# A change to a kernel

A Trainium2 kernel in raw Bass. Each change is traced through the code before it is run; then its result is given, and at the end why.

## The inputs

From the reference program:

~~~python
D_MODEL = 1024
BATCH = 1
SEQ = 1024
DEPTH = 1
HEAD_DIM = 64
N_Q_HEADS = 8
N_KV_HEADS = 2
GROUP = N_Q_HEADS // N_KV_HEADS
ATTN_WIDTH = N_Q_HEADS * HEAD_DIM
KV_WIDTH = N_KV_HEADS * HEAD_DIM
WINDOW = 128
BLOCK = 128
ROPE_THETA = 10000.0
LRU_WIDTH = D_MODEL // 2
LRU_HEADS = 8
LRU_BLOCK = LRU_WIDTH // LRU_HEADS
LRU_C = 8.0
CONV_WIDTH = 4
N_EXPERTS = 32
TOP_K = 4
D_EXPERT = D_MODEL
SWIGLU_LIMIT = 7.0
SWIGLU_ALPHA = 1.702
MOE_CHUNK = 128
NORM_EPS = 1e-6
NEG_INF = -1e30
IN_SPLITS = (ATTN_WIDTH, KV_WIDTH, KV_WIDTH, LRU_WIDTH, LRU_WIDTH, D_MODEL, D_MODEL)
IN_WIDTH = sum(IN_SPLITS)
kernel_name = "hybrid_swa_sink_rglru_moe_block"
_drawn_inputs = setup_inputs
def setup_inputs(seed: int = 0) -> dict:
    key = jax.random.key(seed)
    ks = jax.random.split(key, 24)
    f32 = jnp.float32
    nrm = lambda k, shape, scale: jax.random.normal(k, shape, f32) * scale
    a0 = jax.random.uniform(ks[9], (DEPTH, LRU_WIDTH), f32, 0.9, 0.999)
    s0 = a0 ** (1.0 / LRU_C)
    lru_lambda = jnp.log(s0) - jnp.log1p(-s0)
    return {
        "x": nrm(ks[0], (BATCH, SEQ, D_MODEL), 1.0),
        "positions": jnp.broadcast_to(jnp.arange(SEQ, dtype=jnp.int32), (BATCH, SEQ)),
        "norm_mix_g": 1.0 + nrm(ks[1], (DEPTH, D_MODEL), 0.02),
        "w_in": nrm(ks[2], (DEPTH, D_MODEL, IN_WIDTH), D_MODEL ** -0.5),
        "conv_w": nrm(ks[3], (DEPTH, CONV_WIDTH, LRU_WIDTH), CONV_WIDTH ** -0.5),
        "conv_b": nrm(ks[4], (DEPTH, LRU_WIDTH), 0.01),
        "w_rg": nrm(ks[5], (DEPTH, LRU_HEADS, LRU_BLOCK, LRU_BLOCK), LRU_BLOCK ** -0.5),
        "b_rg": nrm(ks[6], (DEPTH, LRU_WIDTH), 0.01),
        "w_ig": nrm(ks[7], (DEPTH, LRU_HEADS, LRU_BLOCK, LRU_BLOCK), LRU_BLOCK ** -0.5),
        "b_ig": nrm(ks[8], (DEPTH, LRU_WIDTH), 0.01),
        "lru_lambda": lru_lambda,
        "attn_sinks": nrm(ks[10], (DEPTH, N_Q_HEADS), 0.5),
        "w_attn_o": nrm(ks[11], (DEPTH, ATTN_WIDTH, D_MODEL), ATTN_WIDTH ** -0.5),
        "w_lru_o": nrm(ks[12], (DEPTH, LRU_WIDTH, D_MODEL), LRU_WIDTH ** -0.5),
        "w_out": nrm(ks[13], (DEPTH, D_MODEL, D_MODEL), D_MODEL ** -0.5),
        "norm_ffn_g": 1.0 + nrm(ks[14], (DEPTH, D_MODEL), 0.02),
        "w_router": nrm(ks[15], (DEPTH, D_MODEL, N_EXPERTS), D_MODEL ** -0.5),
        "b_router": nrm(ks[16], (DEPTH, N_EXPERTS), 0.01),
        "w_gate_up": nrm(ks[17], (DEPTH, N_EXPERTS, D_MODEL, 2 * D_EXPERT), D_MODEL ** -0.5),
        "b_gate_up": nrm(ks[18], (DEPTH, N_EXPERTS, 2 * D_EXPERT), 0.01),
        "w_down": nrm(ks[19], (DEPTH, N_EXPERTS, D_EXPERT, D_MODEL), D_EXPERT ** -0.5),
        "b_down": nrm(ks[20], (DEPTH, N_EXPERTS, D_MODEL), 0.01),
        "norm_final_g": 1.0 + nrm(ks[21], (D_MODEL,), 0.02),
    }
def setup_inputs(seed=0):
    import zlib
    import numpy as np
    out = dict(_drawn_inputs(seed))
    spreads = {}
    factors = {'b_rg': 22.093,
     'b_ig': 7.015,
     'attn_sinks': 8.0,
     'b_gate_up': 8.0,
     'b_down': 8.0,
     'norm_final_g': 7.556}
    for name, (base, spread) in spreads.items():
        noise = np.random.default_rng([zlib.crc32(name.encode()), seed]).standard_normal(out[name].shape)
        drawn = base * np.exp(spread * noise) if base else spread * noise
        out[name] = __import__('jax').numpy.asarray(drawn.astype(out[name].dtype))
    for name, factor in factors.items():
        out[name] = (out[name] * factor).astype(out[name].dtype)
    return out
~~~

## The kernel

This version passes the check below. Parts that the changes do not touch are left out, as marked.

~~~python
import concourse.bass as bass
from concourse import mybir
from contextlib import ExitStack
import math
SEQ, D = 1024, 1024
P = 128
NT = SEQ // P
KD = D // P
HALF = 512
N_Q, N_KV, HD = 8, 2, 64
GROUP = N_Q // N_KV
QW, KVW, LW = N_Q * HD, N_KV * HD, D // 2
LM = LW // P
CONV = 4
NE, TOPK = 32, 4
# ... lines 16 to 18 left out
NU = 6
SLOTS = 8
# ... lines 21 to 23 left out
UNIT = KD * HALF
SHIFT = 4
SUBS = 24
NBUF = 4
# ... lines 28 to 47 left out
def hybrid_decoder_block(nc, x, positions, norm_mix_g, w_in, conv_w, conv_b, w_rg, b_rg, w_ig, b_ig,
# ... lines 49 to 69 left out
    with ctx:
# ... lines 71 to 75 left out
        def sub_unit(n):
            if n < 16:
                return n // 4, 2 * (n % 4)
            return 4 + (n - 16) // 2 % 2, 4 * ((n - 16) // 4) + 2 * (n % 2)
# ... lines 80 to 94 left out
        w_hi = over("w_hi", [P, NBUF, 2 * HALF], at_ring, 2 * UNIT)
        w_lo = over("w_lo", [P, NBUF, 2 * HALF], at_ring, 3 * UNIT)
# ... lines 97 to 102 left out
        def f32r_view(name, slot_, shape):
            return nc.alloc_sbuf_tensor_at(name, [P] + shape, f32r, offset=at_ring + 4 * int(slot_ * UNIT))
# ... lines 105 to 122 left out
        merged = unit_view(region_m[:, 0:KD * SEQ], KD)
# ... lines 124 to 132 left out
        place = [ring[:, (i + SHIFT) % SLOTS * UNIT:((i + SHIFT) % SLOTS + 1) * UNIT] for i in range(NU)]
# ... lines 134 to 159 left out
        g_hi = [over(f"g_hi{n}", [P, 2 * P], at_m, 7 * SEQ + n * 2 * P)[:] for n in range(2)]
        o_hi, o_lo = pieces("o_hi", OBUF, HALF), pieces("o_lo", OBUF, HALF)
        ow_hi = pieces("ow_hi", 2 * GROUP, P)
        bstage = half_slot(4, 2)[:, 0:3 * D]
# ... lines 164 to 170 stand in the diff
        h2T, gffn = take(D), take(D)
        logit = take(NT * NE).rearrange("p (t e) -> p t e", t=NT)
# ... lines 173 to 191 left out
        mask_b = scratch(NE * NT // 2).bitcast(bf16).rearrange("p (t e) -> p t e", t=NT)
        oh4 = scratch(NT * TOPK * NE).rearrange("p (t k e) -> p t k e", t=NT, k=TOPK)
        at_slot = scratch(NT * NE).rearrange("p (t e) -> p t e", t=NT)
# ... lines 195 to 207 left out
        ones_b, tri_b = sb("ones_b", [P, P], bf16), sb("tri_b", [P, P], bf16)
        iota_e = sb("iota_e", [P, NE])
# ... lines 210 to 229 left out
        psum = ctx.enter_context(nc.psum_tensor("psum", [P, 8 * HALF], f32))
        def bank(n, count=1):
            return psum[:, n * HALF:(n + count) * HALF]
# ... lines 233 to 251 left out
        gate_mm, sgate_done, merged_done = (sem(n) for n in ("gate_mm", "sgate_done", "merged_done"))
        gate_hi, gate_lo, o_hi_done, o_lo_done, ow_hi_done, o_mm = (
            sem(n) for n in ("gate_hi", "gate_lo", "o_hi_done", "o_lo_done", "ow_hi_done", "o_mm"))
        wo_hi_done, wo_lo_done, m_hi_done, m_lo_done = (sem(n) for n in ("wo_hi_done", "wo_lo_done", "m_hi_done", "m_lo_done"))
        columns_done, columns_mm = sem("columns_done"), sem("columns_mm")
        bias_in, bias_done, filled = sem("bias_in"), sem("bias_done"), sem("filled")
        wo_mm, x2_done, h2_done, h2T_mm, h2T_done, logit_mm, logit_done = (
            sem(n) for n in ("wo_mm", "x2_done", "h2_done", "h2T_mm", "h2T_done", "logit_mm", "logit_done"))
        xb_in, acc_out, h2_out = ([sem(f"{n}{q}") for q in range(2)] for n in ("xb_in", "acc_out", "h2_out"))
        gffn_in = sem("gffn_in")
        gexp_in, gexp_done, mask_done, rank_mm, slot_done, entry_built, scattered, count_mm, table_done = (
            sem(n) for n in ("gexp_in", "gexp_done", "mask_done", "rank_mm", "slot_done", "entry_built", "scattered",
                             "count_mm", "table_done"))
        w_arrived = [sem(f"w_arrived{i}") for i in range(NU)]
        first_built, first_meta = sem("first_built"), sem("first_meta")
        rank_read, rowsT_mm, rowsT_done, meta_in, tmeta_in, add_at_done = (
            sem(n) for n in ("rank_read", "rowsT_mm", "rowsT_done", "meta_in", "tmeta_in", "add_at_done"))
        rows_in, trows_in = sem("rows_in"), sem("trows_in")
        hi_done, lo_done, sub_mm, rows_lo_done, act_lo_done = (
            sem(n) for n in ("hi_done", "lo_done", "sub_mm", "rows_lo_done", "act_lo_done"))
# ... lines 272 to 292 left out
        def _(sp):
# ... lines 294 to 331 left out
            for j in range(2, KD):
                sp.wait_ge(gate_mm, KD * (j - 1))
                gates(j)
            sp.wait_ge(gate_mm, KD * KD - KD // 2)
            sp.dma_start(wo_sb[0], w_out_v[:, :, 0:HALF]).then_inc(wo_in[0], 16)
            sp.wait_ge(gate_mm, KD * KD)
            sp.dma_start(wo_sb[1], w_out_v[:, :, HALF:D]).then_inc(wo_in[1], 16)
            sp.wait_ge(o_mm, 16 * KD)
            def unit(i, e):
                col = (0, D, HALF, D + HALF, 0, HALF)[i]
                src = wgu_v if i < 4 else wdn_v
                s_ = src[:, e, :, col:col + HALF] if isinstance(e, int) else (
                    src[:, ds(e, 1), :, col:col + HALF].rearrange("p a k n -> p (a k) n"))
                sp.dma_start(wu[i], s_).then_inc(w_arrived[i], 16)
            sp.wait_ge(xb_in[0], 16)
# ... lines 347 to 352 stand in the diff
                sp.wait_ge(acc_out[q], 16 * (NT // 2))
                sp.wait_ge(h2_out[q], 16 * (NT // 2))
            for i in range(2):
                unit(i, 0)
            sp.wait_ge(rows_in, 16)
# ... lines 358 to 388 left out
        def _(pe):
            mm = nc.tensor.matmul
# ... lines 391 to 403 left out
            def branch(n):
# ... lines 405 to 408 left out
                if kind in ("r", "i"):
                    if kind == "r" and th == 0:
                        pe.wait_ge(conv_done, m + 1)
                    mm(bank(4 + n % 4), bd[:, "ri".index(kind), m, :], xc[:, m, toks], start=True, stop=True).then_inc(branch_mm, 1)
# ... lines 413 to 432 left out
            def project_kv(b, ks):
                if b >= 1 and ks[0] == 0:
                    pe.wait_ge(rope_k_done, b)
                    pe.wait_ge(v_done, b)
                toks = slice(b * P, (b + 1) * P)
                for k in ks:
                    if b == 0:
                        pe.wait_ge(in_lo_done, 2 * KD + k + 1)
                    h_, l_ = hT_hi[:, k, toks], hT_lo[:, k, toks]
                    last = three(bank(1)[:, 0:2 * KVW], h_, l_, wkv_hi[:, k, :], wkv_lo[:, k, :], k == 0, k == KD - 1)
                if ks[-1] == KD - 1:
                    last.then_inc(kv_mm, 1)
# ... lines 445 to 466 left out
            def scores(b):
                pe.wait_ge(qkT_done, 2 * (b + 1))
                if b >= 1:
                    pe.wait_ge(score_read, 2 * b)
                if b >= 2:
                    pe.wait_ge(oT_done, b - 1)
                keys = [(0, 2, b % 4)] if b % 4 < 3 else [(0, 1, 3), (1, 1, 0)]
                for h in range(GROUP):
                    for at_, width, slot_ in keys:
                        for g in range(N_KV):
                            rows = slice(64 * g, 64 * g + 64)
                            c = h * 2 * P + at_ * P
                            last = mm(bank(2 + 2 * g, 2)[:, c:c + width * P], qT[rows, h, :],
                                      kT[rows, slot_ * P:(slot_ + width) * P], start=True, stop=True)
                last.then_inc(score_mm, 1)
# ... lines 482 to 509 left out
            def gate_piece(n):
# ... lines 511 to 516 left out
                for q in range(2):
                    if j >= 1 and k == 0:
                        pe.wait_ge(sgate_done, 4 * j - 2 + 2 * q)
                    cols = slice(q * P, (q + 1) * P)
                    for th in range(2):
                        mm(gate_bank(th, q), hi[:, cols], hT_hi[:, k, th * HALF:(th + 1) * HALF], start=first, stop=False)
                    for th in range(2):
                        mm(gate_bank(th, q), hi[:, cols], hT_lo[:, k, th * HALF:(th + 1) * HALF], start=False, stop=False)
                    for th in range(2):
                        last = mm(gate_bank(th, q), lo[:, cols], hT_hi[:, k, th * HALF:(th + 1) * HALF], start=False, stop=final)
# ... lines 527 to 532 stand in the diff
                project_q(s, range(4, 6))
                if s >= 2:
# ... lines 535 to 549 stand in the diff
            gate_piece(1)
            gate_piece(2)
# ... lines 552 to 560 left out
            def out_pieces(j, lo_, hi_):
                for p_ in range(16 * j + lo_, 16 * j + hi_):
# ... lines 563 to 566 left out
                    if p_ == 16 * j and j >= 1:
                        pe.wait_ge(merged_done, 2 * j)
                    pe.wait_ge(o_lo_done, p_ + 1)
# ... lines 570 to 572 left out
            for j in range(KD):
# ... lines 574 to 577 left out
                done = LEAD
                for k in range(KD):
# ... lines 580 to 586 stand in the diff
                    pe.wait_ge(h2T_done, 2 * t - 1)
                for k in range(KD):
                    last = tr(bank(4, 2)[:, k * P:(k + 1) * P], h2[t % 2][:, k * P:(k + 1) * P], ident[:])
                last.then_inc(h2T_mm, 1)
            def router_mm(t):
# ... lines 592 to 594 left out
                for k in range(KD):
                    q = k % QUART
                    last = mm(bank(6)[NE * q:NE * (q + 1), 0:P], wrt[:, k, :], h2T[:, k * P:(k + 1) * P],
                              start=(k < QUART), stop=(k >= QUART))
                last.then_inc(logit_mm, 1)
            def router_sum(t):
                pe.wait_ge(h2T_done, 2 * t + 2)
# ... lines 602 to 630 stand in the diff
                if 2 <= t < NT + 2:
                    router_sum(t - 2)
# ... lines 633 to 647 left out
            def rows_turn():
                for k in range(KD):
                    last = tr(bank(6, 2)[:, k * P:(k + 1) * P], rows_g[:, k * P:(k + 1) * P], ident[:])
                last.then_inc(rowsT_mm, 1)
            pe.sem_inc(sub_mm, NBUF)
            pe.sem_inc(tgate_mm)
# ... lines 654 to 665 stand in the diff
            BIAS_COL = (0, D, HALF, D + HALF, 2 * D, 2 * D + HALF)
            with pe.Fori(0, MAXS // GROUP_STEPS) as group:
                with pe.If(group * GROUP_STEPS < total):
                    with pe.Fori(0, GROUP_STEPS) as nth:
                        j = group * (GROUP_STEPS) + nth
                        with pe.If(j < total):
# ... lines 672 to 675 left out
                            def piece(n):
                                i, k0 = sub_unit(n)
# ... lines 678 to 681 left out
                                pe.wait_ge(hi_done, j * SUBS + n + 1)
                                for q in range(2):
                                    ks = slice((k0 + q) * P, (k0 + q + 1) * P)
# ... lines 685 to 687 left out
                                pe.wait_ge(lo_done, j * SUBS + n + 1)
# ... lines 689 to 705 left out
                            for n in range(SUBS):
# ... lines 707 to 722 left out
                                if n == NEXT_ROWS_AT:
                                    with pe.If(more > 0):
                                        wait_reg(pe, rows_in, j * 16 + 32)
# ... lines 726 to 750 left out
        def _(act):
# ... lines 752 to 809 left out
            for m in range(LM):
                act.wait_ge(om_done, m + 1)
                act.activation(xr[:, m, 3:3 + SEQ], xr[:, m, 3:3 + SEQ], ACT.Sqrt, scale=-1.0).then_inc(sqrt_done, 1)
# ... lines 813 to 824 left out
            def gate_high(n):
# ... lines 826 to 828 left out
                if n >= 2:
                    act.wait_ge(gate_mm, n - 1)
                act.activation(g_hi[n % 2], g_sb[j % 2][:, k, :], ACT.Copy, scale=gmix[:, k:k + 1]).then_inc(gate_hi, 1)
            def qkT_out(b):
# ... lines 833 to 835 left out
                act.activation(qT, bank(6), ACT.Copy).then_inc(qkT_done, 1)
                act.activation(kT[:, (b + 1) % 4 * P:((b + 1) % 4 + 1) * P], bank(7)[:, 0:P], ACT.Copy).then_inc(qkT_done, 1)
            def pT_out(b, g):
# ... lines 839 to 841 left out
                act.activation(pT[g], bank(6, 2), ACT.Copy).then_inc(pT_done, 1)
# ... lines 843 to 850 left out
            def oT_out(b):
# ... lines 852 to 854 left out
                act.activation(oT[:, :, b * P:(b + 1) * P], value_bank(b).rearrange("p (h q) -> p h q", h=GROUP),
                               ACT.Copy).then_inc(oT_done, 1)
# ... lines 857 to 878 left out
            def weight_high(r):
# ... lines 880 to 884 left out
                act.activation(ow_hi[r % 8], (wao_sb, wlo_sb)[q][:, k, j * P:(j + 1) * P], ACT.Copy).then_inc(ow_hi_done, 1)
            def out_high(p_):
                r, th = p_ // 2, p_ % 2
                k, q = r // 2 % 4, r % 2
                if p_ == 0:
                    act.wait_ge(oT_done, NT)
                if p_ >= OBUF:
                    act.wait_ge(o_mm, p_ - OBUF + 1)
                act.activation(o_hi[p_ % OBUF], (oT, lruT)[q][:, k, th * HALF:(th + 1) * HALF], ACT.Copy).then_inc(o_hi_done, 1)
            def sigmoids(j):
                act.wait_ge(gate_mm, KD * (j + 1))
                if j >= 1:
                    act.wait_ge(merged_done, 2 * j)
                for q in range(2):
                    for th in range(2):
# ... lines 900 to 905 stand in the diff
            for r in range(1, 8):
                weight_high(r)
            for p_ in range(OBUF):
                out_high(p_)
            for j in range(KD):
                last = j == KD - 1
                if not last:
# ... lines 913 to 919 stand in the diff
                for p_ in range(4, 7):
                    out_high(16 * j + p_)
# ... lines 922 to 931 left out
            def h2T_out(t):
# ... lines 933 to 935 left out
                act.activation(h2T, bank(4, 2), ACT.Copy).then_inc(h2T_done, 1)
            def part_out(t):
                act.wait_ge(logit_mm, 2 * t + 1)
                act.activation(part, bank(6)[:, 0:P], ACT.Copy).then_inc(h2T_done, 1)
            def wo_high(q):
                half = q // 4
                if q % 4 == 0:
                    act.wait_ge(wo_in[half], 16)
                    act.wait_ge(gate_mm, (KD * KD - KD // 2, KD * KD)[half])
                cols = slice((q % 4) * D, (q % 4 + 1) * D)
# ... lines 946 to 963 stand in the diff
                if t >= 2:
                    part_out(t - 2)
                act.wait_ge(x2_done, t + 1)
# ... lines 967 to 969 left out
                act.activation(h2[t % 2], xb[t % 2], ACT.Square, accum_out=ssq[:, 1, t:t + 1]).then_inc(ssq_done, 1)
                act.wait_ge(ssq_done, NT + t + 1)
                act.activation(rms[:, 1, t:t + 1], ssq[:, 1, t:t + 1], ACT.Sqrt, bias=eps[:], scale=1.0 / D).then_inc(rms_done, 1)
                if t + 2 < NT:
# ... lines 974 to 986 stand in the diff
            def rowsT_out():
                act.activation(rows_hi[:], bank(6, 2), ACT.Copy).then_inc(rowsT_done, 1)
            def high(n, j):
                i, k0 = sub_unit(n)
                if k0 == 0:
                    wait_reg(act, w_arrived[i], j * 16 + 16)
                act.wait_ge(sub_mm, j * SUBS + n + 1)
                act.activation(w_hi[:, n % NBUF, :], place[i][:, k0 * HALF:(k0 + 2) * HALF], ACT.Copy).then_inc(hi_done, 1)
# ... lines 995 to 1003 left out
            with act.Fori(0, MAXS // GROUP_STEPS) as group:
                with act.If(group * GROUP_STEPS < total):
                    with act.Fori(0, GROUP_STEPS // 2) as nth:
                        pair = group * (GROUP_STEPS // 2) + nth
                        for u in range(2):
                            j = pair * 2 + u
                            with act.If(j < total):
# ... lines 1011 to 1014 left out
                                def actT_out(half):
                                    act.wait_ge(actT_mm, j * 2 + half + 1)
                                    act.activation(act_hi[:, half * HALF:(half + 1) * HALF], bank(2 * half), ACT.Copy).then_inc(actT_done, 1)
# ... lines 1018 to 1021 left out
                                for n in range(NBUF, SUBS):
# ... lines 1023 to 1031 left out
                                    if n == 17:
                                        with act.If(tail > 0):
                                            wait_reg(act, trowsT_mm, before + 1)
                                            act.activation(rowsT_tail, bank(7)[:, 0:KD * TAIL], ACT.Copy).then_inc(trowsT_done, 1)
# ... lines 1036 to 1039 left out
                                with act.If(tail > 0):
                                    wait_reg(act, tactT_mm, before + 1)
                                    act.activation(actT_tail, bank(3)[:, 0:2 * P], ACT.Copy).then_inc(tactT_done, 1)
# ... lines 1043 to 1067 left out
        def _(pool):
# ... lines 1069 to 1097 left out
            g.memset(ones_b[:], 1.0).then_inc(small_built, 1)
# ... lines 1099 to 1124 left out
            pool.wait_ge(merged_done, 2 * KD)
            g.dma_start(gffn, norm_ffn_g[0][None, :].to_broadcast([P, D])).then_inc(gffn_in, 16)
            for t in range(2):
                g.dma_start(xb[t], x_t[t]).then_inc(xb_in[t], 16)
# ... lines 1129 to 1134 left out
            def scatter(t):
                pool.wait_ge(slot_done, t + 1)
                for k in range(TOPK):
                    g.indirect_dma_start(out=slot_tab, out_offset=bass.IndirectOffsetOnAxis(ap=slot_i[:, t, k:k + 1], axis=0),
                                         in_=entry[:, t, k, :], in_offset=None, bounds_check=NE * SEQ - 1,
                                         oob_is_err=False).then_inc(scattered, 16)
            pool.wait_ge(entry_built, 3)
            pool.wait_ge(filled, 16 * (NE * SEQ // (P * FILL)))
            for t in range(NT):
                pool.wait_ge(x2_done, t + 1)
                g.dma_start(acc_t[t], xb[t % 2]).then_inc(acc_out[t % 2], 16)
                pool.wait_ge(h2_done, t + 1)
                g.dma_start(h2_t[t], h2[t % 2]).then_inc(h2_out[t % 2], 16)
# ... lines 1148 to 1156 stand in the diff
            chunks = slot_tab[0:NE * SEQ].rearrange("(c s) w -> c s w", s=P)
            quarters = slot_tab[P:].rearrange("(c s) w -> c s w", s=TAIL)
            def gather(u):
                g.indirect_dma_start(out=rows_g, out_offset=None, in_=h2_rows,
                                     in_offset=bass.IndirectOffsetOnAxis(ap=meta[:, u, 0:1], axis=0),
                                     bounds_check=SEQ - 1, oob_is_err=False).then_inc(rows_in, 16)
            def tail_rows(u, e, c):
                for q in range(QUART):
                    g.dma_start(meta_t[TAIL * q:TAIL * (q + 1), u, :],
                                quarters[ds(e * (SEQ // TAIL) + c * QUART, 1)].rearrange("a s w -> (a s) w")).then_inc(tmeta_in, 16)
            def tail_gather(u, nth):
                wait_reg(pool, tmeta_in, nth * (16 * QUART) + 16 * QUART)
                g.tensor_tensor(out=add_at[:, u:u + 1], in0=meta_t[:, u, 2:3], in1=quart[:], op=ALU.add).then_inc(add_at_done, 1)
                g.indirect_dma_start(out=rows_tg[0:TAIL], out_offset=None, in_=h2_rows,
                                     in_offset=bass.IndirectOffsetOnAxis(ap=meta_t[0:TAIL, u, 0:1], axis=0),
# ... lines 1172 to 1177 stand in the diff
            for half in (slice(0, HALF), slice(HALF, 3 * QC), slice(3 * QC, D)):
                signal = tadded if half.start == 3 * QC else added
# ... lines 1180 to 1187 left out
            with pool.Fori(0, MAXS // GROUP_STEPS) as group:
                with pool.If(group * GROUP_STEPS < total):
                    with pool.Fori(0, GROUP_STEPS // 2) as nth:
                        pair = group * (GROUP_STEPS // 2) + nth
                        for u in range(2):
                            j = pair * 2 + u
                            with pool.If(j < total):
# ... lines 1195 to 1198 left out
                                with pool.If(more > 0):
                                    g.dma_start(meta[:, 1 - u, :], chunks[ds(e_next * (SEQ // P) + c_next, 1)].rearrange("a s w -> (a s) w")).then_inc(meta_in, 16)
# ... lines 1201 to 1211 left out
                                g.indirect_dma_start(out=acc_rows, out_offset=bass.IndirectOffsetOnAxis(ap=meta[:, u, 0:1], axis=0),
                                                     in_=yrow[u], in_offset=None, bounds_check=SEQ - 1, oob_is_err=False,
                                                     compute_op=ALU.add).then_inc(added, 16)
                                with pool.If(tail > 0):
                                    wait_reg(pool, add_at_done, before + 1)
                                    wait_reg(pool, ty_done, before + 2)
                                    g.indirect_dma_start(out=acc_rows.rearrange("t (q c) -> (t q) c", q=QUART),
                                                         out_offset=bass.IndirectOffsetOnAxis(ap=add_at[:, u:u + 1], axis=0),
                                                         in_=yrow_t, in_offset=None, bounds_check=SEQ * QUART - 1, oob_is_err=False,
                                                         compute_op=ALU.add).then_inc(tadded, 16)
# ... lines 1222 to 1224 left out
        def _(dve):
# ... lines 1226 to 1238 left out
            def hT_low(t):
                dve.wait_ge(hT_hi_done, t + 1)
                v.tensor_tensor(out=hT_lo[:, :, t * P:(t + 1) * P], in0=bank(2 * (t % 2), 2).rearrange("p (k n) -> p k n", k=KD),
                                in1=hT_hi[:, :, t * P:(t + 1) * P].bitcast(f32), op=ALU.subtract).then_inc(hT_lo_done, 1)
            in_at = [0]
            def in_low(dst, src, hi):
                for k in range(KD):
                    in_at[0] += 1
                    dve.wait_ge(in_hi_done, in_at[0])
                    v.scalar_tensor_tensor(out=dst[:, k, :], in0=src[:, k, :], scalar=gmix[:, k:k + 1], in1=hi[:, k, :].bitcast(f32),
                                           op0=ALU.mult, op1=ALU.subtract).then_inc(in_lo_done, 1)
# ... lines 1250 to 1311 left out
            for m in range(LM):
# ... lines 1313 to 1316 left out
                v.scalar_tensor_tensor(out=xr[:, m, 3:3 + SEQ], in0=a2, scalar=1.0, in1=xr[:, m, 3:3 + SEQ],
                                       op0=ALU.add, op1=ALU.mult).then_inc(om_done, 1)
            for m in range(LM):
                dve.wait_ge(sqrt_done, m + 1)
                then(v.tensor_tensor(out=xr[:, m, 3:3 + SEQ], in0=xr[:, m, 3:3 + SEQ], in1=igate[:, m, :], op=ALU.mult))
                v.tensor_tensor_scan(igate[:, m, :], xc[:, m, :], xr[:, m, 3:3 + SEQ], 0.0, ALU.mult, ALU.add).then_inc(scan_done, 1)
# ... lines 1323 to 1329 left out
            def rope(b, heads, mm_done, rope_done):
# ... lines 1331 to 1343 left out
                v.tensor_tensor(out=qk[:, heads, 32:64], in0=pa, in1=pb, op=ALU.add).then_inc(rope_done, 1)
            def rope_q(b):
                rope(b, slice(0, N_Q), q_mm, rope_q_done)
            def rope_kv(b):
                rope(b, slice(N_Q, N_Q + N_KV), kv_mm, rope_k_done)
                v.tensor_copy(vrow[:, (b + 1) % 4, :], bank(1)[:, KVW:2 * KVW]).then_inc(v_done, 1)
            def score_scale(b, g):
# ... lines 1351 to 1353 left out
                v.scalar_tensor_tensor(out=prob_of(b, g), in0=bank(2 + 2 * g, 2).rearrange("p (h k) -> p h k", h=GROUP),
                                       scalar=HD ** -0.5, in1=bc((mask[:] if b else mask_first)[:, None, :], [P, GROUP, 2 * P]),
                                       op0=ALU.mult, op1=ALU.add).then_inc(score_read, 1)
            def score_max(b, g):
# ... lines 1358 to 1362 left out
                v.tensor_tensor(out=esink[:, hs], in0=sink[:, hs], in1=negm[:, hs], op=ALU.add).then_inc(negm_done, 1)
# ... lines 1364 to 1370 left out
            def gate_low(n):
                j, k = n // KD, n % KD
                dve.wait_ge(gate_hi, n + 1)
                v.scalar_tensor_tensor(out=g_lo[j % 2][:, k, :], in0=g_sb[j % 2][:, k, :], scalar=gmix[:, k:k + 1],
                                       in1=g_hi[n % 2].bitcast(f32), op0=ALU.mult, op1=ALU.subtract).then_inc(gate_lo, 1)
            def wo_low(q):
                half, cols = q // 4, slice((q % 4) * D, (q % 4 + 1) * D)
                dve.wait_ge(wo_hi_done, q + 1)
                v.tensor_tensor(out=wo_lo[half][:, cols], in0=wo_sb[half].rearrange("p k n -> p (k n)")[:, cols],
                                in1=wo_hi[half][:, cols].bitcast(f32), op=ALU.subtract).then_inc(wo_lo_done, 1)
# ... lines 1381 to 1386 left out
            def out_low(p_):
                r, th = p_ // 2, p_ % 2
                k, q = r // 2 % 4, r % 2
                dve.wait_ge(o_hi_done, p_ + 1)
                v.tensor_tensor(out=o_lo[p_ % OBUF], in0=(oT, lruT)[q][:, k, th * HALF:(th + 1) * HALF],
                                in1=o_hi[p_ % OBUF].bitcast(f32), op=ALU.subtract).then_inc(o_lo_done, 1)
            def bias_part(j):
                if j == 0:
                    dve.wait_ge(bias_in, 96)
                    then(v.tensor_scalar(bstage[0:96, D:2 * D], bstage[0:96, D:2 * D], 1.0, None, ALU.add))
                    then(v.tensor_copy(bias3[0:96, :], bstage[0:96, :]))
                if j in (1, 2):
                    cols = slice(3 * HALF * (j - 1), 3 * HALF * j)
                    then(v.tensor_tensor(out=bstage[0:96, cols], in0=bstage[0:96, cols], in1=bias3[0:96, cols], op=ALU.subtract))
                if j in (3, 4):
                    rows = slice(32 * (j - 2), 32 * (j - 1))
                    then(v.tensor_copy(bias3[rows, :], bstage[rows, :]))
                if j in (5, 6):
                    cols = slice(3 * HALF * (j - 5), 3 * HALF * (j - 4))
                    v.tensor_tensor(out=bstage[64:96, cols], in0=bstage[64:96, cols], in1=bias3[64:96, cols],
                                    op=ALU.subtract).then_inc(bias_done, 1)
            rope_kv(0)
# ... lines 1409 to 1414 stand in the diff
                    rope_q(s)
                score_scale(b, 0)
                score_scale(b, 1)
                if s == NT:
# ... lines 1419 to 1425 stand in the diff
                    gate_low(2)
                normalise(b, 0)
# ... lines 1428 to 1433 left out
            def merge(j, th):
                dve.wait_ge(o_mm, 16 * j + 12 + th + 1)
                dve.wait_ge(sgate_done, 4 * j + 4)
                mg = merged[:, j, th * HALF:(th + 1) * HALF]
                v.tensor_tensor(out=mg, in0=sgate[th][0], in1=bank((6 + 2 * th) % 8), op=ALU.mult)
# ... lines 1439 to 1444 stand in the diff
            for r in range(1, 8):
                weight_low(r)
            for p_ in range(OBUF):
                out_low(p_)
            for j in range(KD):
                last = j == KD - 1
                if not last:
# ... lines 1452 to 1463 stand in the diff
                    out_low(16 * j + p_)
                weight_low(8 * (j + 1))
# ... lines 1466 to 1478 left out
            def top(t):
                dve.wait_ge(logit_mm, 2 * t + 2)
                v.tensor_tensor(out=logit[:, t, :], in0=bank(6)[:, P:P + NE], in1=brt[:], op=ALU.add).then_inc(logit_done, 1)
                dve.wait_ge(logit_done, t + 1)
                then(v.max(top_v[:, t, :], logit[:, t, :]))
                v.tensor_tensor(out=gate4[:, t, :], in0=top_v[:, t, 0:TOPK], in1=bc(top_v[:, t, 0:1], [P, TOPK]),
                                op=ALU.subtract).then_inc(gexp_in, 1)
                then(v.max_index(top_i[:, t, :], top_v[:, t, :], logit[:, t, :]))
                then(v.tensor_copy(top_f[:, t, :], top_i[:, t, :]))
                then(v.tensor_tensor(out=oh4[:, t], in0=bc(iota_e[:, None, :], [P, TOPK, NE]),
                                     in1=bc(top_f[:, t, 0:TOPK, None], [P, TOPK, NE]), op=ALU.is_equal))
                with nc.allow_low_precision(reason="zeros and ones"):
                    v.tensor_reduce(out=mask_b[:, t, :], in_=oh4[:, t].rearrange("p k e -> p e k"), axis=AX,
                                    op=ALU.max).then_inc(mask_done, 1)
            def place_rows(t):
                dve.wait_ge(gexp_done, t + 1)
                then(v.reciprocal(gsum[:, t:t + 1], gsum[:, t:t + 1]))
                if t == 0:
# ... lines 1497 to 1503 stand in the diff
                then(v.tensor_reduce(out=slot_f[:, t, :], in_=oh4[:, t], axis=AX, op=ALU.add))
                v.tensor_copy(slot_i[:, t, :], slot_f[:, t, :]).then_inc(slot_done, 1)
            def first_rows(lo, hi):
                ts = slice(lo, hi)
                n = hi - lo
                v.tensor_reduce(out=first_at[:, ts], in_=slot_f[:, ts, :], axis=AX, op=ALU.min)
                then(v.scalar_tensor_tensor(out=first_w[:, ts, :], in0=slot_f[:, ts, :], scalar=float(SEQ),
                                            in1=entry[:, ts, :, 1].bitcast(f32), op0=ALU.is_lt, op1=ALU.mult))
                v.tensor_reduce(out=first_row[:, ts, 1:2], in_=first_w[:, ts, :], axis=AX, op=ALU.add)
# ... lines 1513 to 1530 stand in the diff
                v.scalar_tensor_tensor(out=h2[t % 2], in0=xb[t % 2], scalar=rinv[:, 1, t:t + 1], in1=gffn,
                                       op0=ALU.mult, op1=ALU.mult).then_inc(h2_done, 1)
                if t + 2 < NT:
# ... lines 1534 to 1548 stand in the diff
            first_rows(NT - 2, NT)
            dve.wait_ge(count_mm, 2)
            v.tensor_scalar(meta[:, 0, 0:1], bank(5)[:, 0:1], float(FAR), None, ALU.add)
# ... lines 1552 to 1571 left out
            then(v.tensor_reduce(out=tab_c[:, 2:3], in_=begun, axis=AX, op=ALU.add))
            then(v.scalar_tensor_tensor(out=tab_c[:, 2:3], in0=tab_c[:, 1:2], scalar=-float(P), in1=tab_c[:, 2:3],
                                        op0=ALU.mult, op1=ALU.add))
            then(v.tensor_scalar(oh_c[:, 0:1], tab_c[:, 2:3], float(P), None, ALU.is_gt))
            then(v.scalar_tensor_tensor(out=tab_c[:, 2:3], in0=tab_c[:, 2:3], scalar=float(P + TAIL), in1=oh_c[:, 0:1],
# ... lines 1577 to 1582 stand in the diff
            later, now = slice(1, NJ), slice(0, MAXS + 1)
            then(v.memset(zero, 0.0))
            then(v.tensor_tensor_scan(upto, short, zero, 0.0, ALU.add, ALU.add))
            then(v.tensor_tensor(out=upto, in0=upto, in1=short, op=ALU.subtract))
# ... lines 1587 to 1589 left out
            for part, unit_ in ((short, 65536.0), (expert, 131072.0)):
                then(v.scalar_tensor_tensor(out=word[:, now], in0=part[:, later], scalar=unit_, in1=word[:, now],
                                            op0=ALU.mult, op1=ALU.add))
            then(v.tensor_copy(ends[:], cinc[:, NE - 1:NE]))
            v.tensor_copy(step_table[0:1], word).then_inc(table_done, 1)
            dve.wait_ge(table_done, 1)
# ... lines 1596 to 1613 stand in the diff
                    with dve.Fori(0, GROUP_STEPS // 2) as nth:
                        pair = group * (GROUP_STEPS // 2) + nth
                        for u in range(2):
                            j = pair * 2 + u
                            with dve.If(j < total):
# ... lines 1619 to 1636 left out
                                def actT_low(half):
                                    dve.wait_ge(actT_done, j * 2 + half + 1)
                                    v.tensor_tensor(out=act_lo[:, half * HALF:(half + 1) * HALF], in0=bank(2 * half),
                                                    in1=act_hi[:, half * HALF:(half + 1) * HALF].bitcast(f32),
                                                    op=ALU.subtract).then_inc(act_lo_done, 1)
# ... lines 1642 to 1657 left out
                                with dve.If(more > 0):
                                    dve.wait_ge(rowsT_done, j + 2)
                                    rows_low()
                                    dve.wait_ge(sub_mm, j * SUBS + NBUF + TAIL_ACT_AT + 1)
# ... lines 1662 to 1686 left out
    half = HD // 2
# ... lines 1688 to 1695 left out
~~~

## The check

Each version is built for the chip and then run in the instruction-level simulator with its race detector on. The run must end, and the outputs must be finite and agree with the reference within bounds. A version can fail by a data race, a semaphore race, a deadlock, NaN or inf, wrong values, a read of memory that it has not written, or a refusal by the build. The simulator fills memory that was never written with NaN and refuses most reads of bytes that still belong to an earlier tile.

## Change 1, to the kernel above

~~~diff
--- before.py
+++ after.py
@@ -164,7 +164,14 @@
         wo_lo = [over(f"wo_lo{q}", [P, UNIT], at_ring, (4 + q) * UNIT) for q in range(2)]
         wo_hi = [over(f"wo_hi{q}", [P, UNIT], at_ring, (6 + q) * UNIT) for q in range(2)]
         m_hi = [over(f"m_hi{q}", [P, KD, P], at_s, 1536 + q * D) for q in range(2)]
+        m_first = f32r_view("m_first", 1, [KD, P])
         m_lo = over("m_lo", [P, KD, SEQ], at_m, 0)
+        def high_of(t):
+            return m_first if t == 0 else m_hi[t % 2]
+        def rank_bank(t):
+            return 2 if t in (NT - 4, NT - 2) else 7
+        def out_banks(t):
+            return 2 * ((t + 1) % 2)
         at[0] = 0
         xb = [take(D), take(D)]
         h2 = [take(D), take(D)]
@@ -347,6 +354,7 @@
             sp.wait_ge(xb_in[1], 16)
             sp.wait_ge(gffn_in, 16)
             unit(4, 0)
+            sp.wait_ge(wo_mm, 1)
             unit(5, 0)
             sp.wait_ge(wo_mm, NT)
             for q in range(2):
@@ -527,6 +535,7 @@
                 last.then_inc(gate_mm, 1)
             project_kv(0, range(KD))
             project_q(0, range(KD))
+            project_kv(1, range(KD))
             for s in range(1, NT):
                 project_q(s, range(0, 4))
                 turn_qk(s - 1)
@@ -535,15 +544,14 @@
                     turn_prob(s - 2, 0)
                 project_q(s, range(6, KD))
                 scores(s - 1)
-                project_kv(s, range(0, 4))
                 if s >= 2:
+                    project_kv(s, range(0, 4))
                     turn_prob(s - 2, 1)
-                project_kv(s, range(4, KD))
-                if s >= 2:
+                    project_kv(s, range(4, KD))
                     values(s - 2)
             turn_qk(NT - 1)
+            scores(NT - 1)
             turn_prob(NT - 2, 0)
-            scores(NT - 1)
             turn_prob(NT - 2, 1)
             gate_piece(0)
             values(NT - 2)
@@ -580,7 +588,7 @@
                     gate_piece((j + 1) * KD + k)
                     out_pieces(j, done, done + PER_GATE[k])
                     done += PER_GATE[k]
-            pe.wait_ge(merged_done, 2 * KD)
+            pe.wait_ge(sgate_done, 4 * KD)
             def router_T(t):
                 pe.wait_ge(h2_done, t + 1)
                 if t >= 1:
@@ -602,29 +610,35 @@
                 mm(bank(6)[:, P:P + NE], part, eq[:], start=True, stop=True).then_inc(logit_mm, 1)
             def rank(t):
                 pe.wait_ge(mask_done, t + 1)
-                if t >= 1:
+                if 1 <= t < NT - 4:
                     pe.wait_ge(rank_read, t)
+                if t > NT - 4:
+                    pe.wait_ge(rank_read, t - 1)
                 for s in range(t + 1):
-                    last = mm(bank(7)[:, 0:NE], (tri_b if s == t else ones_b)[:], mask_b[:, s, :],
+                    last = mm(bank(rank_bank(t))[:, 0:NE], (tri_b if s == t else ones_b)[:], mask_b[:, s, :],
                               start=(s == 0), stop=(s == t))
                 last.then_inc(rank_mm, 1)
             for t in range(NT + 3):
                 if t < NT:
                     if t >= 2:
                         pe.wait_ge(x2_done, t - 1)
-                    pe.wait_ge(m_lo_done, t + 1)
+                    if t == 1:
+                        pe.wait_ge(merged_done, 2 * KD)
+                    pe.wait_ge(m_lo_done, t + 2 if t else 1)
                     for half in range(2):
                         if half == 1 and t >= 2:
                             router_mm(t - 2)
                         for k in range(KD):
                             if t == 0 and k % 2 == 0:
                                 pe.wait_ge(wo_lo_done, half * 4 + k // 2 + 1)
+                            if t == 0 and half == 0 and k == KD - 1:
+                                pe.wait_ge(m_lo_done, 2)
                             left = m_lo[:, k, t * P:(t + 1) * P]
                             right = slice(k * HALF, (k + 1) * HALF)
-                            acc = bank(2 * (t % 2) + half)
-                            mm(acc, m_hi[t % 2][:, k, :], wo_hi[half][:, right], start=(k == 0), stop=False)
+                            acc = bank(out_banks(t) + half)
+                            mm(acc, high_of(t)[:, k, :], wo_hi[half][:, right], start=(k == 0), stop=False)
                             mm(acc, left, wo_hi[half][:, right], start=False, stop=False)
-                            last = mm(acc, m_hi[t % 2][:, k, :], wo_lo[half][:, right], start=False, stop=(k == KD - 1))
+                            last = mm(acc, high_of(t)[:, k, :], wo_lo[half][:, right], start=False, stop=(k == KD - 1))
                     last.then_inc(wo_mm, 1)
                 if NT <= t < NT + 2:
                     router_mm(t - 2)
@@ -654,12 +668,12 @@
             pe.sem_inc(tup_mm)
             pe.sem_inc(tdown_mm)
             pe.wait_ge(slot_done, NT)
-            pe.wait_ge(rows_in, 16)
-            rows_turn()
             pe.wait_ge(columns_done, 1)
             for q in range(4):
                 last = tr(bank(0)[0:1, q * P:(q + 1) * P], tab_c[:, q:q + 1], ident[:])
             last.then_inc(columns_mm, 1)
+            pe.wait_ge(rows_in, 16)
+            rows_turn()
             pe.wait_ge(table_done, 1)
             total = pe.value_load(ends[0:1, 0:1], min_val=1, max_val=MAXS)
             pe.wait_ge(bias_done, 3)
@@ -900,6 +914,10 @@
                         act.activation(sgate[th][q], bank(2 + 2 * th + q), ACT.Sigmoid).then_inc(sgate_done, 1)
                         if q == 0 and th == 0:
                             out_high(16 * j + 3)
+            def merged_high_first(ks):
+                act.wait_ge(gate_mm, KD * KD)
+                act.wait_ge(merged_done, 2 * KD - 2 if ks.start == 0 else 2 * KD - 1)
+                act.activation(m_first[:, ks, :], merged[:, ks, 0:P], ACT.Copy).then_inc(m_hi_done, 1)
             gate_high(6)
             weight_high(0)
             gate_high(7)
@@ -913,7 +931,10 @@
                     gate_high((j + 1) * KD)
                 sigmoids(j)
                 if last:
-                    for p_ in range(4, 16):
+                    out_high(16 * j + 4)
+                    out_high(16 * j + 5)
+                    merged_high_first(slice(0, KD - 1))
+                    for p_ in range(6, 16):
                         out_high(16 * j + p_)
                     break
                 gate_high((j + 1) * KD + 1)
@@ -946,18 +967,20 @@
                 act.activation(wo_hi[half][:, cols], wo_sb[half].rearrange("p k n -> p (k n)")[:, cols],
                                ACT.Copy).then_inc(wo_hi_done, 1)
             def merged_high(t):
-                if t % 4 == 0:
-                    act.wait_ge(merged_done, 2 * KD - 1 + t // 4)
-                if t >= 2:
+                if t == 1:
+                    act.wait_ge(o_lo_done, 16 * KD)
+                if t == 4:
+                    act.wait_ge(merged_done, 2 * KD)
+                if t >= 3:
                     act.wait_ge(wo_mm, t - 1)
                 act.activation(m_hi[t % 2][:], merged[:, :, t * P:(t + 1) * P], ACT.Copy).then_inc(m_hi_done, 1)
             def gate_exp(t):
                 act.wait_ge(gexp_in, t + 1)
                 act.activation(gate4[:, t, :], gate4[:, t, :], ACT.Exp, accum_out=gsum[:, t:t + 1]).then_inc(gexp_done, 1)
-            wo_high(0)
-            wo_high(1)
-            merged_high(0)
-            for q in range(2, 8):
+            for q in range(4):
+                wo_high(q)
+            merged_high_first(slice(KD - 1, KD))
+            for q in range(4, 8):
                 wo_high(q)
             merged_high(1)
             for t in range(NT):
@@ -974,13 +997,15 @@
                     merged_high(t + 2)
                 if t >= 1:
                     h2T_out(t - 1)
-                if t >= 3:
+                if 3 <= t < NT - 2:
                     gate_exp(t - 3)
             part_out(NT - 2)
+            for t in range(NT - 5, NT - 2):
+                gate_exp(t)
             h2T_out(NT - 1)
             part_out(NT - 1)
-            for t in range(NT - 3, NT):
-                gate_exp(t)
+            gate_exp(NT - 2)
+            gate_exp(NT - 1)
             act.wait_ge(bias_done, 2)
             act.activation(bias3[64:96, :], bstage[64:96, :], ACT.Copy).then_inc(bias_done, 1)
             act.wait_ge(bias_done, 3)
@@ -1148,9 +1173,10 @@
                 if t + 2 < NT:
                     pool.wait_ge(acc_out[t % 2], 16 * (t // 2 + 1))
                     g.dma_start(xb[t % 2], x_t[t + 2]).then_inc(xb_in[t % 2], 16)
-                if t >= 3:
+                if 3 <= t < NT - 2:
                     scatter(t - 3)
-            scatter(NT - 3)
+            scatter(NT - 5)
+            scatter(NT - 4)
             for q in range(2):
                 pool.wait_ge(acc_out[q], 16 * (NT // 2))
                 pool.wait_ge(h2_out[q], 16 * (NT // 2))
@@ -1172,6 +1198,7 @@
                                      bounds_check=SEQ - 1, oob_is_err=False).then_inc(trows_in, 16)
             pool.wait_ge(first_meta, 1)
             gather(0)
+            scatter(NT - 3)
             scatter(NT - 2)
             scatter(NT - 1)
             pool.wait_ge(scattered, 16 * NT * TOPK)
@@ -1409,6 +1436,7 @@
             rope_q(0)
             lru_out(0)
             lru_out(1)
+            rope_kv(1)
             for s in range(1, NT + 1):
                 b = s - 1
                 if s < NT:
@@ -1419,7 +1447,7 @@
                     gate_low(0)
                     gate_low(1)
                 score_max(b, 0)
-                if s < NT:
+                if 2 <= s < NT:
                     rope_kv(s)
                 score_max(b, 1)
                 if s == NT:
@@ -1439,6 +1467,10 @@
                 dve.wait_ge(o_mm, 16 * j + 14 + th + 1)
                 then(v.tensor_tensor(out=sgate[th][1], in0=sgate[th][1], in1=bank((7 + 2 * th) % 8), op=ALU.mult))
                 v.tensor_tensor(out=mg, in0=mg, in1=sgate[th][1], op=ALU.add).then_inc(merged_done, 1)
+            def merged_low_first(ks):
+                dve.wait_ge(m_hi_done, 1 if ks.start == 0 else 2)
+                v.tensor_tensor(out=m_lo[:, ks, 0:P], in0=merged[:, ks, 0:P], in1=m_first[:, ks, :].bitcast(f32),
+                                op=ALU.subtract).then_inc(m_lo_done, 1)
             gate_low(6)
             weight_low(0)
             gate_low(7)
@@ -1452,12 +1484,17 @@
                     gate_low((j + 1) * KD)
                 out_low(16 * j + 3)
                 if last:
-                    for p_ in range(4, 16):
+                    out_low(16 * j + 4)
+                    out_low(16 * j + 5)
+                    merged_low_first(slice(0, KD - 1))
+                    for p_ in range(6, 16):
                         out_low(16 * j + p_)
                     wo_low(0)
                     wo_low(1)
                     merge(j, 0)
-                    merge(j, 1)
+                    merged_low_first(slice(KD - 1, KD))
+                    wo_low(2)
+                    wo_low(3)
                     break
                 gate_low((j + 1) * KD + 1)
                 for p_ in range(4, 7):
@@ -1497,7 +1534,8 @@
                     dve.wait_ge(entry_built, 3)
                 v.tensor_tensor(out=entry[:, t, :, 1].bitcast(f32), in0=gate4[:, t, :], in1=bc(gsum[:, t:t + 1], [P, TOPK]), op=ALU.mult)
                 dve.wait_ge(rank_mm, t + 1)
-                v.scalar_tensor_tensor(out=at_slot[:, t, :], in0=iota_e[:], scalar=float(SEQ), in1=bank(7)[:, 0:NE],
+                v.scalar_tensor_tensor(out=at_slot[:, t, :], in0=iota_e[:], scalar=float(SEQ),
+                                       in1=bank(rank_bank(t))[:, 0:NE],
                                        op0=ALU.mult, op1=ALU.add).then_inc(rank_read, 1)
                 dve.wait_ge(rank_read, t + 1)
                 then(v.tensor_tensor(out=oh4[:, t], in0=oh4[:, t], in1=bc(at_slot[:, t, None, :], [P, TOPK, NE]), op=ALU.mult))
@@ -1513,18 +1551,18 @@
                 v.tensor_tensor(out=first_hot[:, ts, :], in0=bc(iota_s[:, None, :], [P, n, P]),
                                 in1=bc(first_at[:, ts, None], [P, n, P]), op=ALU.is_equal).then_inc(first_built, 1)
             def merged_low(t):
-                dve.wait_ge(m_hi_done, t + 1)
+                dve.wait_ge(m_hi_done, t + 2)
                 v.tensor_tensor(out=m_lo[:, :, t * P:(t + 1) * P], in0=merged[:, :, t * P:(t + 1) * P],
                                 in1=m_hi[t % 2][:].bitcast(f32), op=ALU.subtract).then_inc(m_lo_done, 1)
-            merged_low(0)
-            for q in range(2, 8):
+            for q in range(4, 8):
                 wo_low(q)
+            merge(KD - 1, 1)
             merged_low(1)
             dve.wait_ge(gffn_in, 16)
             for t in range(NT):
                 dve.wait_ge(wo_mm, t + 1)
                 dve.wait_ge(xb_in[t % 2], 16 * (t // 2 + 1))
-                v.tensor_tensor(out=xb[t % 2], in0=bank(2 * (t % 2), 2), in1=xb[t % 2], op=ALU.add).then_inc(x2_done, 1)
+                v.tensor_tensor(out=xb[t % 2], in0=bank(out_banks(t), 2), in1=xb[t % 2], op=ALU.add).then_inc(x2_done, 1)
                 dve.wait_ge(rms_done, NT + t + 1)
                 v.reciprocal(rinv[:, 1, t:t + 1], rms[:, 1, t:t + 1]).then_inc(rinv_done, 1)
                 dve.wait_ge(rinv_done, NT + t + 1)
@@ -1534,15 +1572,16 @@
                     merged_low(t + 2)
                 if t >= 2:
                     top(t - 2)
-                if t >= 3:
+                if 3 <= t < NT - 2:
                     place_rows(t - 3)
-                if t >= 1:
-                    bias_part(t - 1)
+                if t < NT - 1:
+                    bias_part(t)
             top(NT - 2)
-            place_rows(NT - 3)
+            for t in range(NT - 5, NT - 2):
+                place_rows(t)
+            top(NT - 1)
             v.tensor_scalar(first_row[:, :, 0], iota_t[:], iota_p, float(-FAR), ALU.add, ALU.add)
             first_rows(0, NT - 2)
-            top(NT - 1)
             place_rows(NT - 2)
             place_rows(NT - 1)
             dve.wait_ge(slot_done, NT)
@@ -1577,6 +1616,12 @@
                                         op0=ALU.is_le, op1=ALU.mult))
             then(v.tensor_tensor(out=tab_c[:, 3:4], in0=cinc[:, NE - 1:NE], in1=iota_p, op=ALU.subtract))
             v.tensor_scalar(tab_c[:, 3:4], tab_c[:, 3:4], 2.0, None, ALU.is_ge).then_inc(columns_done, 1)
+            def low(n, j):
+                i, k0 = sub_unit(n)
+                dve.wait_ge(hi_done, j * SUBS + n + 1)
+                v.tensor_tensor(out=w_lo[:, n % NBUF, :], in0=place[i][:, k0 * HALF:(k0 + 2) * HALF],
+                                in1=w_hi[:, n % NBUF, :].bitcast(f32), op=ALU.subtract).then_inc(lo_done, 1)
+            low(0, 0)
             dve.wait_ge(columns_mm, 1)
             then(v.tensor_copy(tab_f[:, 0:4, :], bank(0)[0:1, 0:4 * P].rearrange("p (q j) -> p q j", q=4)[:, :, 0:NJ]))
             expert, chunk, short, again, zero, upto, word = (tab_f[:, q, :] for q in range(7))
@@ -1596,18 +1641,13 @@
             total = dve.value_load(ends[0:1, 0:1], min_val=1, max_val=MAXS)
             def selector(e):
                 v.tensor_copy(sel_cur[0:96, :], eq[0:96, ds(e, 1)].to_broadcast([96, P])).then_inc(sel_ready, 1)
-            def low(n, j):
-                i, k0 = sub_unit(n)
-                dve.wait_ge(hi_done, j * SUBS + n + 1)
-                v.tensor_tensor(out=w_lo[:, n % NBUF, :], in0=place[i][:, k0 * HALF:(k0 + 2) * HALF],
-                                in1=w_hi[:, n % NBUF, :].bitcast(f32), op=ALU.subtract).then_inc(lo_done, 1)
             def rows_low():
                 v.tensor_tensor(out=rows_lo[:], in0=bank(6, 2), in1=rows_hi[:].bitcast(f32),
                                 op=ALU.subtract).then_inc(rows_lo_done, 1)
             selector(0)
             dve.wait_ge(rowsT_done, 1)
             rows_low()
-            for n in range(NBUF):
+            for n in range(1, NBUF):
                 low(n, 0)
             with dve.Fori(0, MAXS // GROUP_STEPS) as group:
                 with dve.If(group * GROUP_STEPS < total):
~~~

### Trace

1. Hunks in order.
- `m_first` at ring slot 1; helpers `high_of`, `rank_bank` (2 or 7) and `out_banks` (2,3 for even t, 0,1 for odd t).
- SP: `wo_mm >= 1` before `unit(5,0)`.
- PE: `project_kv(1)` hoisted; `scores(NT-1)` placed before `turn_prob(NT-2,0)`.
- PE: output projection starts on `sgate_done`; new `m_lo_done` counts; rank waits changed.
- PE: column transposes placed before `rows_turn`.
- ACT: `merged_high_first` in two parts; `wo_high` order; `gate_exp` order.
- Pool: scatters 3 to 7 regrouped.
- DVE: `rope_kv(1)` hoisted; `merged_low_first`; `wo_low`/`merge` order; `rank_bank` and `out_banks` reads; `bias_part` one trip earlier; `place_rows`/`top` order; `low(0,0)` before the table.

2. Slot 1 after `m_first`. `place[i]` is slot (i+4)%8, so unit 4 is slot 0 and unit 5 is slot 1. `m_first` takes 1024 of that slot's 4096 elements. PE reads it only at t=0, and DVE reads it before `m_lo_done` 2, on which that PE pass waits. `sp.wait_ge(wo_mm, 1)` therefore covers both readers before `unit(5,0)` overwrites the slot. Before it, the write waits for `gate_mm` 64. The earlier occupant of slot 1 is in left-out lines, so an overlap there cannot be settled.

3. Are the first values of `m_first` ready? `ks`=0..6 waits for `merged_done` 14, which is `merge(6,1)`. `ks`=7 waits for 15, which is `merge(7,0)`, covering tokens 0 to 511. Both parts use tokens 0 to 127 only. The subtraction into `m_lo` for those tokens follows `m_hi_done` 1 and 2, so ACT has read `merged` by then, even if the two share bytes.

4. Counts for the later tiles. `m_hi_done` is 2 after the first tile and t+2 after tile t, matching `merged_low`'s wait. `m_lo_done` is 1 for k=0..6, 2 for k=7, then 3 for t=1 and 9 for t=7, matching `t + 2`. PE waits for 2 before k=7 of half 0, so half 1 is covered. Tile 3 reuses `m_hi[1]` from tile 1 after `wo_mm` 2, and tile 4 reuses `m_hi[0]` after 3. Tile 2 is the first use of `m_hi[0]`. `merged_high(4)` needs tokens from 512 and waits for `merged_done` 16.

5. PSUM at the start of the projection. The sigmoids read banks 2 to 5. `merge(7,0)` reads 6 and 7; `merge(7,1)` reads 0 and 1. PE at t=0 writes banks 2 and 3 after `sgate_done` 32, the last sigmoid. At t=1 it writes 0 and 1 after `merged_done` 16. The new parity is what keeps the early start off banks 0 and 1. DVE reads through the same `out_banks(t)`, and `x2_done >= t-1` guards each reuse.

6. Can the start form a cycle? ACT runs `wo_high(0..3)`, then waits for `merged_done` 15. DVE reaches `merge(7,0)` after only `wo_low(0)` and `wo_low(1)`. DVE then waits for `m_hi_done` 2, does `wo_low(2..3)`, `wo_low(4..7)` and `merge(7,1)`. `merge(7,1)` needs `o_mm` 128, issued by PE before its t loop. The chain moves on. `merged_high(1)`'s wait for `o_lo_done` 128 is met by DVE's `out_low` calls, which precede `wo_low(0)`.

7. The earlier `wo_high(2..3)` and `wo_low(2..7)` write slots 4 to 6 with less of `o_mm` finished than before. DVE is ordered after `o_mm` 127 by `merge(7,0)`. ACT's `wo_high(2..3)` has the `out_high` waits, `gate_mm`, `wo_in[0]` and `merged_done` 14. The places of `o_hi`, `o_lo`, `sgate` and the weight pieces are left out. This is an open exposure, without a printed overlap.

8. Rank banks. Tiles 0..3, 5 and 7 use bank 7; tiles 4 and 6 use bank 2. Tiles 1..3 wait for `rank_read` t. Tile 5 waits for 4 (tile 3 read), tile 6 for 5 (tile 4 read), tile 7 for 6 (tile 5 read). Does tile 4 hit DVE's bank 2 read for output tile 6? If `rank(4)` follows `router_sum(5)` in trip 7, it is behind `h2T_done` 12. ACT's `part_out(5)` gives that count, in ACT trip 7, after its trip 6 wait for `x2_done` 7. That closes the collision, which the Trainium skill's PSUM page says would be a hardware error per bank and quadrant. The exact place of the `rank` call is left out.

9. Order at the tail. DVE in-loop does `place_rows(0..2)` at t=3..5, and `rank(3)` needs `rank_read` 3, which those give. After the loop, `top(6)` needs `logit_mm` 14, from `part_out(6)` and `router_sum(6)`. Then places 3..5 need `gexp_done` 6; ACT does exps 3..5 before `h2T_out(7)`, and `gexp_in` 6 exists from `top(5)`. `rank(5)` needs only place 3. `top(7)` then needs `h2T_out(7)` and `part_out(7)`, neither waiting on it. `rank(7)` needs mask 8 and `rank_read` 6. No cycle appears.

10. `first_rows(0, NT-2)` reads slots 0..5, all placed before. Pool scatters 0..2 in the loop, 3 and 4 after it, and 5..7 after `gather(0)`: each tile once, so `scattered` still totals 16*NT*TOPK. `first_meta` does not need the scatters in the printed lines.

11. `rope_kv(1)` overwrites the K heads of `qk` that `turn_qk(0)` reads. Is it held? `rope_q(1)` had the same hazard and is a single call to shared `rope`, whose wait lines are left out. A wait inside `rope` would hold both. PE reaches `turn_qk(0)` without needing `rope_kv(1)`, so such a wait resolves. `project_kv(1)` waits for `rope_k_done` 1 and `v_done` 1, already given by `rope_kv(0)`. Blocks 2..7 keep one call each.

12. `scores(7)` before `turn_prob(6,0)`: it needs `qkT_done` 16. `turn_prob` output goes to banks 6 and 7, which `turn_qk(7)` filled just before, so ACT must already drain `qkT_out(7)` first. `score_read` 14 and `oT_done` 6 come from earlier blocks.

13. `low(0,0)` waits for `hi_done` 1 before the table is built. `columns_done` is incremented first, so PE can do the columns and then `rows_turn`; ACT may drain rows before or after `high(0,0)`. Only a `table_done` wait on ACT ahead of `high(0,0)` would deadlock, and lines 995 to 1003 are left out. `low` is now defined before its first call, and `range(1, NBUF)` keeps one increment per piece.

14. `bias_part(0..6)` now runs at t=0..6; parts 5 and 6 still give `bias_done` 2. Where `bias_in` is issued is left out.

15. Weighing: no printed line shows a fault. The riskiest new access is `rank(4)` in bank 2, closed by the `h2T_done` 12 chain. Next is `m_first`, closed by `wo_mm` 1. Residual risk lies in unseen ring overlays and in ACT's order around `high(0,0)`. The forecast is a pass.

Verdict before the run: it passes the check (chance of passing: 73 in 100).

### Result

The version passed the check. It also gave the right result on a Trainium2 chip.

## Why change 1 passed

A near version failed with a data race:

~~~text
PsumBankConflict: PSUM bank conflict (core 0): PE WRITE(psum) and the earlier DVE READ(psum) both use PSUM bank 7, partitions 0-31, and nothing orders them: the earlier instruction is DVE instruction #716 and engine PE is only synchronized with DVE instructions through #713.
[cut]
~~~

From that version to this one:

~~~diff
--- before.py
+++ after.py
@@ -169,4 +169,6 @@
         def high_of(t):
             return m_first if t == 0 else m_hi[t % 2]
+        def rank_bank(t):
+            return 2 if t in (NT - 4, NT - 2) else 7
         def out_banks(t):
             return 2 * ((t + 1) % 2)
@@ -609,8 +611,10 @@
             def rank(t):
                 pe.wait_ge(mask_done, t + 1)
-                if t >= 2:
+                if 1 <= t < NT - 4:
+                    pe.wait_ge(rank_read, t)
+                if t > NT - 4:
                     pe.wait_ge(rank_read, t - 1)
                 for s in range(t + 1):
-                    last = mm(bank(7)[:, NE * (t % 2):NE * (t % 2 + 1)], (tri_b if s == t else ones_b)[:], mask_b[:, s, :],
+                    last = mm(bank(rank_bank(t))[:, 0:NE], (tri_b if s == t else ones_b)[:], mask_b[:, s, :],
                               start=(s == 0), stop=(s == t))
                 last.then_inc(rank_mm, 1)
@@ -1532,5 +1536,5 @@
                 dve.wait_ge(rank_mm, t + 1)
                 v.scalar_tensor_tensor(out=at_slot[:, t, :], in0=iota_e[:], scalar=float(SEQ),
-                                       in1=bank(7)[:, NE * (t % 2):NE * (t % 2 + 1)],
+                                       in1=bank(rank_bank(t))[:, 0:NE],
                                        op0=ALU.mult, op1=ALU.add).then_inc(rank_read, 1)
                 dve.wait_ge(rank_read, t + 1)
~~~

The place most easily broken is `rank(t)`: PE writes the next tile's ranks while DVE may still read the last tile's. In the near version every rank used bank 7, split by columns as `NE * (t % 2)`, and `rank(t)` waited only for `rank_read` t - 1. That orders the read of tile t - 2 but leaves the read of tile t - 1 open. The message names a PE write and DVE read #716 in bank 7, with PE synchronized only through #713; it does not name the tiles, which are likely neighbours.

The deciding rule is in the message and in the Trainium skill's PSUM page: two engines in one bank and quadrant must be ordered even when their columns are disjoint.

In this version tiles 1 to 3 wait for `rank_read` t, so every earlier read is done. Tiles 4 and 6 use bank 2; 5 and 7 use bank 7. `rank(5)` waits for 4 (tile 3 read), `rank(6)` for 5 (tile 4 read) and `rank(7)` for 6 (tile 5 read), each the last user of its own bank. `rank(4)` has no `rank_read` wait. If it follows `router_sum(5)`, `h2T_done` 12 puts it behind ACT's `x2_done` 7 wait, so DVE has read output tile 6 from bank 2. The `rank` call itself is in left-out lines.

The trace in hindsight. The forecast was right. Step 8 decided it: it recounted the banks and the `rank_read` values and followed the bank 2 chain. Step 1 says "scatters 3 to 7 regrouped"; only 3, 4 and 5 move, while 6 and 7 still follow `gather(0)`. Step 13 says "Only a `table_done` wait on ACT ahead of `high(0,0)` would deadlock"; a wait there for `sel_ready` or `rows_lo_done` would too, as DVE gives both after `low(0,0)`. Steps 2, 7, 8, 11, 13 and 14 leaned on left-out lines: ring overlays, the `rank` call, `rope`'s waits, ACT's order and `bias_in`. The simulator pass settles these for the checker; the separate chip run shows a right result there.

To carry over. When a wait on a PSUM read is relaxed by one tile, check that neighbouring tiles use different banks, not just different columns, and that the borrowed bank's last reader on another engine is ordered before the write.
